# A change to a kernel

A Trainium2 kernel in Tile for eight cores. Each change is traced through the code before it is run; then its result is given, and at the end why.

## The inputs

From the reference program:

~~~python
D_MODEL = 1024
BATCH = 1
SEQ = 2048
DEPTH = 1
GRID_W = 64
CTX_LEN = 256
HEAD_DIM = 64
ATT_W = D_MODEL // 2
NA_HEADS = ATT_W // HEAD_DIM
NA_ROWS_MAX = 8
NA_COLS = 16
NA_QCOLS = 16
SG_W = D_MODEL // 4
SG_GROUPS = 4
SG_CHUNK = 128
CV_W = D_MODEL // 4
CV_GROUPS = 4
CV_KERNEL = 31
MIX_W = ATT_W + SG_W + CV_W
N_IN = 3 * ATT_W + 2 * SG_W + 2 * CV_W
D_FF = 256 * ((8 * D_MODEL // 3 + 255) // 256)
FFN_KERNEL = 3
EPS = 1e-6
NEG_INF = -1e30
kernel_name = "hybrid_natten_gmlp_conformer_dit"
_drawn_inputs = setup_float32
def setup_float32(seed: int = 0) -> dict:
    key = jax.random.key(0)
    ks = jax.random.split(key, 24)
    D = D_MODEL
    def n(k, shape, s):
        return jax.random.normal(k, shape, jnp.float32) * s
    return {
        "x": n(ks[0], (BATCH, SEQ, D), 1.0),
        "c": n(ks[1], (BATCH, D), 1.0),
        "ctx": n(ks[2], (BATCH, CTX_LEN, D), 1.0),
        "c_ctx": n(ks[3], (D,), 1.0),
        "ada_w": n(ks[4], (DEPTH, D, 6 * D), 0.5 * D ** -0.5),
        "ada_b": n(ks[5], (DEPTH, 6 * D), 0.02),
        "norm1_g": 1.0 + n(ks[6], (DEPTH, D), 0.05),
        "w_in": n(ks[7], (DEPTH, D, N_IN), D ** -0.5),
        "na_rpb": n(ks[8], (DEPTH, NA_HEADS, 2 * NA_ROWS_MAX - 1, 2 * NA_COLS - 1), 0.5),
        "sg_norm_g": 1.0 + n(ks[9], (DEPTH, SG_W), 0.05),
        "sg_norm_b": n(ks[10], (DEPTH, SG_W), 0.02),
        "sg_w": n(ks[11], (DEPTH, SG_GROUPS, SG_CHUNK, SG_CHUNK), SG_CHUNK ** -0.5),
        "sg_b": 1.0 + n(ks[12], (DEPTH, SG_GROUPS, SG_CHUNK), 0.1),
        "cv_w": n(ks[13], (DEPTH, CV_KERNEL, CV_W), CV_KERNEL ** -0.5),
        "cv_b": n(ks[14], (DEPTH, CV_W), 0.02),
        "cv_norm_g": 1.0 + n(ks[15], (DEPTH, CV_W), 0.05),
        "cv_norm_b": n(ks[16], (DEPTH, CV_W), 0.02),
        "w_out": n(ks[17], (DEPTH, MIX_W, D), MIX_W ** -0.5),
        "norm2_g": 1.0 + n(ks[18], (DEPTH, D), 0.05),
        "ffn_w_up": n(ks[19], (DEPTH, D, 2 * D_FF), D ** -0.5),
        "ffn_conv_w": n(ks[20], (DEPTH, FFN_KERNEL, D_FF), FFN_KERNEL ** -0.5),
        "ffn_conv_b": n(ks[21], (DEPTH, D_FF), 0.02),
        "ffn_w_down": n(ks[22], (DEPTH, D_FF, D), D_FF ** -0.5),
        "final_norm_g": 1.0 + n(ks[23], (D,), 0.05),
    }
def setup_float32(seed=0):
    import zlib
    import numpy as np
    out = dict(_drawn_inputs(seed))
    spreads = {}
    factors = {'ctx': 3.263,
     'norm1_g': 4.757,
     'na_rpb': 7.868,
     'sg_norm_g': 8.0,
     'sg_norm_b': 22.964,
     'sg_b': 5.053,
     'cv_b': 48.034,
     'cv_norm_g': 51.378,
     'cv_norm_b': 174.631,
     'norm2_g': 3.609,
     'ffn_conv_b': 26.999}
    for name, (base, spread) in spreads.items():
        noise = np.random.default_rng([zlib.crc32(name.encode()), seed]).standard_normal(out[name].shape)
        drawn = base * np.exp(spread * noise) if base else spread * noise
        out[name] = __import__('jax').numpy.asarray(drawn.astype(out[name].dtype))
    for name, factor in factors.items():
        out[name] = (out[name] * factor).astype(out[name].dtype)
    return out
def setup_inputs():
    return {k: jnp.asarray(v).astype(jnp.bfloat16) for k, v in setup_float32(0).items()}
~~~

## The kernel

This version passes the check below. Parts that the changes do not touch are left out, as marked.

~~~python
import contextlib
import numpy as np
import ml_dtypes
import concourse.bass as bass
import concourse.tile as tile
from concourse import mybir
from concourse.libnrt import (
    PhysicalAddress,
    get_dma_mask_from_physical,
    logical_to_physical_core_id,
)
F32 = mybir.dt.float32
BF = mybir.dt.bfloat16
ACT = mybir.ActivationFunctionType
ALU = mybir.AluOpType
AX = mybir.AxisListType
ALL = ("core_a", "core_b", "hbm")
NC8 = [list(range(8))]
HS = 664
def input_shard_spec():
    return {
        "ctx": (None, ALL, None),
    }
# ... lines 24 to 26 left out
        for rq in range(4):
# ... lines 28 to 36 left out
def _edge_table():
    e = np.ones((8, 128, 2), np.float32)
    e[0, :, 0] = 0.0
    e[7, :, 1] = 0.0
    return e
def _peer(arm, r):
    base = arm.logical - arm.logical % 8
    ph = logical_to_physical_core_id(base + r, arm.node_id_4, trn_type="TRN2")
    return PhysicalAddress.from_phys(ph, node_id=arm.node_id_4), get_dma_mask_from_physical(
        arm.pa.phys, ph
    )
def _pick(mask, n):
    es = [e for e in range(16) if mask >> e & 1][:n]
    assert len(es) == n, (hex(mask), n)
    return sum(1 << e for e in es)
def _two_masks(m1, m2):
    if bin(m1).count("1") <= bin(m2).count("1"):
        a = _pick(m1, 8)
        b = _pick(m2 & ~a, 8)
    else:
        b = _pick(m2, 8)
        a = _pick(m1 & ~b, 8)
    return a, b
def kernel(tc, ins, outs):
    nc = tc.nc
    sp, act, dve, pool, pe = nc.sync, nc.scalar, nc.vector, nc.gpsimd, nc.tensor
    out = outs[0]
    x2d = ins["x"][0]
    ENG = mybir.EngineType
    mask_d = nc.inline_tensor(_mask_table(), name="mask_tab")
    edge_d = nc.inline_tensor(_edge_table(), name="edge_tab")
    ident_d = nc.inline_tensor(np.eye(128).astype(ml_dtypes.bfloat16), name="ident_tab")
    tab_d = nc.dram_tensor("rpb_tab", [32 * (8 * HS + 1)], BF)
    outbuf = nc.dram_tensor("outbuf", [8, 256, 1024], BF)
    es = contextlib.ExitStack()
    with es:
        es.enter_context(tc.manual_schedule(engines={ENG.Pool, ENG.SP}))
        cp = es.enter_context(tc.sbuf_pool(name="const", bufs=1))
        AR = es.enter_context(tc.sbuf_pool(name="arena", bufs=1))
        tp = es.enter_context(tc.sbuf_pool(name="tmp", bufs=2))
        class Region:
            def __init__(self, base, size):
                self.cur, self.end = base, base + size
            def tile(self, shape, dt=BF, name="t"):
                n = int(np.prod(shape[1:])) * mybir.dt.size(dt)
                n = (n + 31) // 32 * 32
                off = self.cur
                self.cur += n
                assert self.cur <= self.end, (name, self.cur, self.end)
                return AR.tile(shape, dt, name=name, offset=off)
        def tmp(n=256, dt=F32):
            return tp.tile([128, 288], F32, tag="f", name="ftmp", bufs=7)[:, 0:n]
        K = 1024
        w_in = Region(0, 40 * K).tile([128, 8, 2560], BF, name="w_in")
        w_out = Region(40 * K, 16 * K).tile([128, 8, 1024], BF, name="w_out")
        diag = Region(64 * K, 16 * K).tile([128, 62, 128], BF, name="diag")
        ada2 = Region(80 * K, 8 * K).tile([128, 8, 512], BF, name="ada2")
        EA = Region(88 * K, 20 * K)
        A = Region(108 * K, 37 * K)
        mod_a1 = cp.tile([128, 8, 4], F32, name="mod_a1")
        mod_a2 = cp.tile([128, 8, 4], F32, name="mod_a2")
        kvc = cp.tile([128, 8, 8, 32], BF, name="kvc")
        kvprev = cp.tile([128, 2064], BF, name="kvprev")
        kvnext = cp.tile([128, 2064], BF, name="kvnext")
        eprev = cp.tile([128, 8], BF, name="eprev")
        enext = cp.tile([128, 8], BF, name="enext")
        cc = es.enter_context(
            tc.collective(
                replica_groups=NC8,
                shared_outs=[
                    mod_a1[:], mod_a2[:], kvc[:], kvprev[:], kvnext[:], eprev[:], enext[:],
                    outbuf[:, :, :],
# ... lines 109 to 112 left out
        s_m1, s_m2, s_kc, s_kv, s_e, s_o0, s_o1, s_o2 = cc.sems
        spid = sp.partition_id()
        rowsc = cp.tile([16, 128], BF, name="rowsc")
        rows0 = cp.tile([64, 128], BF, name="rows0")
        ident = cp.tile([128, 128], BF, name="ident")
# ... lines 118 to 120 left out
        xs = EA.tile([128, 2, 1024], BF, name="xs")
        xh = EA.tile([64, 1024], BF, name="xh")
        ada1 = EA.tile([128, 8, 256], BF, name="ada1")
        ada_src = ins["ada_w"][0].rearrange("(k p) c -> p k c", p=128)
        def load_x(j):
            sp.dma_start(out=xs[:, j, :], in_=x2d[bass.ds(spid * 256 + 128 * j, 128), :])
        def load_ada1(k):
            sp.dma_start(out=ada1[:, k : k + 4], in_=ada_src[:, k : k + 4, bass.ds(spid * 256, 256)])
# ... lines 129 to 132 left out
        sp.dma_start(out=xh[0:16], in_=x2d[bass.ds((spid * 256 + 2032) % 2048, 16), :])
        sp.dma_start(out=xh[16:32], in_=x2d[bass.ds((spid * 256 + 256) % 2048, 16), :])
        sp.dma_start(out=xh[32:64], in_=ins["ctx"][0])
        sp.dma_start(out=rows0[0:48], in_=ins["ada_b"][0].rearrange("(a b) -> a b", b=128))
        sp.dma_start(out=rows0[48:56], in_=ins["norm1_g"][0].rearrange("(a b) -> a b", b=128))
        sp.dma_start(out=rows0[56:64], in_=ins["norm2_g"][0].rearrange("(a b) -> a b", b=128))
        rows2 = cp.tile([62, 128], BF, name="rows2")
        sp.dma_start(out=rows2[:], in_=ins["cv_w"][0].rearrange("k (a b) -> (k a) b", b=128))
        tb = A.tile([8, HS], BF, name="tb")
# ... lines 142 to 145 left out
        win_src = ins["w_in"][0].rearrange("(k p) c -> p k c", p=128)
        def load_win(lo):
            for k in range(8):
                sp.dma_start(out=w_in[:, k, lo : lo + 512], in_=win_src[:, k, lo : lo + 512])
        load_win(512)
        load_win(1024)
        rows1 = cp.tile([102, 128], BF, name="rows1")
        sp.dma_start(out=rows1[0:2], in_=ins["cv_b"][0].rearrange("(a b) -> a b", b=128))
        sp.dma_start(out=rows1[2:4], in_=ins["cv_norm_g"][0].rearrange("(a b) -> a b", b=128))
        sp.dma_start(out=rows1[4:6], in_=ins["cv_norm_b"][0].rearrange("(a b) -> a b", b=128))
        sp.dma_start(out=rows1[6:28], in_=ins["ffn_conv_b"][0].rearrange("(a b) -> a b", b=128))
# ... lines 157 to 159 left out
        sp.dma_start(out=rows1[94:102], in_=ins["final_norm_g"][:].rearrange("(a b) -> a b", b=128))
        load_win(0)
        dve.tensor_scalar(out=tb[:], in0=tb[:], scalar1=-1.0, scalar2=None, op0=ALU.mult)
        sp.dma_start(
            out=bass.AP(tab_d, 0, [[HS, 8], [8 * HS + 1, 32], [1, HS]]),
            in_=tb[:].unsqueeze(1).broadcast_to([8, 32, HS]),
        )
        mask = A.tile([128, 2, 480], BF, name="mask")
        sp.dma_start(
            out=mask[:].rearrange("p a b -> p (a b)"),
            in_=mask_d[bass.ds(spid, 1), :, :].rearrange("o p c -> (o p) c"),
        )
        sgw = A.tile([128, 4, 128], BF, name="sgw")
        sp.dma_start(out=sgw[:], in_=ins["sg_w"][0].rearrange("g p q -> p g q"))
        load_win(1536)
        bias = A.tile([128, 8, 1216], BF, name="bias")
        def load_bias(half):
            for rq in range(4):
                off = 32 + (3 - rq) * 40 + (7 if half else 15)
                sp.dma_start(
                    out=bias[rq * 32 : rq * 32 + 32, :, half * 736 : half * 736 + 480],
                    in_=bass.AP(tab_d, off, [[8 * HS, 32], [HS, 8], [1, 480]]),
                )
        load_bias(0)
        sng = A.tile([128, 256], BF, name="sng")
        snb = A.tile([128, 256], BF, name="snb")
        sp.dma_start(out=sng[:], in_=ins["sg_norm_g"][0:1, :].partition_broadcast(128))
        sp.dma_start(out=snb[:], in_=ins["sg_norm_b"][0:1, :].partition_broadcast(128))
        edge = cp.tile([128, 2], F32, name="edge")
        sp.dma_start(out=edge[:], in_=edge_d[bass.ds(spid, 1), :, :].rearrange("o p c -> (o p) c"))
# ... lines 190 to 195 left out
        sgb = A.tile([128, 2, 128], BF, name="sgb")
# ... lines 197 to 207 left out
        def load_up(i):
            w = Region(up_off[i] * K, 8 * K).tile([128, 2, 8, 256], BF, name=f"w_up{i}")
            for s in (1, 0):
                for k in range(0, 8, 2):
                    sp.dma_start(
                        out=w[:, s, k : k + 2],
                        in_=up_src[:, k : k + 2, s * 2816 + i * 256 : s * 2816 + i * 256 + 256],
                    )
            w_up[i] = w
        load_up(0)
        eps = cp.tile([128, 1], F32, name="eps")
        dve.memset(eps[:], 1e-6)
        junk = cp.tile([128, 1], F32, name="junk")
        act.activation(junk[:], eps[:], ACT.Tanh)
        ones = cp.tile([128, 128], BF, name="ones")
        dve.memset(ones[:], 1.0)
        bd = cp.tile([128, 128], BF, name="bd")
# ... lines 225 to 227 left out
        nhalf = cp.tile([128, 1], F32, name="nhalf")
        dve.memset(nhalf[:], -0.5)
        onesf = cp.tile([128, 128], F32, name="onesf")
        dve.memset(onesf[:], 1.0)
        bd2 = cp.tile([128, 2], BF, name="bd2")
# ... lines 233 to 235 left out
        ss = cp.tile([128, 3], F32, name="ss")
# ... lines 237 to 239 left out
        def mm_tile(shape, dt=F32, name="mm"):
            return ps.tile(shape, dt, tag="a", name=name, bufs=8)
        colsc = cp.tile([128, 16], F32, name="colsc")
# ... lines 243 to 245 left out
        th = cp.tile([128, 16], F32, name="th")
# ... lines 247 to 250 left out
        cs = cp.tile([128, 8, 2], BF, name="cs")
# ... lines 252 to 263 left out
        mm1 = cp.tile([128, 4], F32, name="mm1")
        dve.tensor_copy(out=mm1[:], in_=pm[:])
        identf = cp.tile([128, 128], F32, name="identf")
        dve.tensor_copy(out=identf[:], in_=ident[:])
        xsq = EA.tile([128, 1024], BF, name="xsq")
        xsq2 = EA.tile([128, 1024], BF, name="xsq2")
# ... lines 270 to 278 left out
        rs1 = cp.tile([128, 3], F32, name="rs1")
        qz = cp.tile([128, 8, 256], BF, name="qz")
        pool.memset(qz[:], 0.0)
        inc = cc.remote_dma_broadcast_einops(
            mod_a1[:], mm1[:], remote_sem=s_m1, repeat="R p c -> S p R c"
        )
        cc.wait_inc(s_m1, inc, acquire=[mod_a1[:]])
        pool.tensor_tensor(out=rs1[:], in0=ss[:], in1=nhalf[:].broadcast_to([128, 3]), op=ALU.pow)
        pool.memset(bias[:, :, 480:736], 0.0)
        xT = cp.tile([128, 8, 320], BF, name="xT")
# ... lines 289 to 311 left out
        RSb = EA.tile([128, 320], BF, name="RSb")
        act.copy(RSb[:], prs[:])
        xnT = EA.tile([128, 8, 320], BF, name="xnT")
# ... lines 315 to 319 left out
        cols0 = cp.tile([128, 64], F32, name="cols0")
        p0 = mm_tile([128, 64], BF)
        pe.transpose(p0[:], rows0[:], ident[0:64, 0:64])
        dve.tensor_copy(out=cols0[:], in_=p0[:])
        mod1 = cp.tile([128, 16, 2], F32, name="mod1")
        dve.tensor_tensor(
            out=mod1[:], in0=mod_a1[:].rearrange("p r (i s) -> p (r i) s", s=2),
            in1=cols0[:, 0:16].unsqueeze(2).broadcast_to([128, 16, 2]), op=ALU.add,
        )
        A1 = cp.tile([128, 8, 2], F32, name="A1")
# ... lines 330 to 334 left out
        hT = A.tile([128, 8, 320], BF, name="hT")
        for k in range(8):
# ... lines 337 to 345 left out
            else:
# ... lines 347 to 349 left out
                )
        def winmm(p, col, lo, hi):
            for k in range(8):
                pe.matmul(
                    p, lhsT=w_in[:, k, col : col + 128], rhs=hT[:, k, lo:hi],
                    start=(k == 0), stop=(k == 7),
                )
        kvc_m = A.tile([128, 8, 32], BF, name="kvc_m")
# ... lines 358 to 361 left out
        inc = cc.remote_dma_broadcast_einops(
            kvc[:], kvc_m[:], remote_sem=s_kc, repeat="R p t c -> S p t R c"
        )
        cc.wait_inc(s_kc, inc, acquire=[kvc[:]])
        kvown = cp.tile([128, 2064], BF, name="kvown")
        dve.memset(kvown[:, 1024:2064], 1.0)
        def kof(t_):
            return t_[:, 0:1024].rearrange("p (t c) -> p t c", t=4)
        def vof(t_):
            return t_[:, 1024:2064].rearrange("p (j f) -> p j f", j=2)
# ... lines 372 to 389 left out
        def neighbours(sem, src_to_prev, dst_at_prev, src_to_next, dst_at_next):
            for arm in tc.SwitchCoreId([ENG.Pool], n=256):
                r = arm.logical % 8
                pp, m1 = _peer(arm, (r + 7) % 8)
                pn, m2 = _peer(arm, (r + 1) % 8)
                a, b = _two_masks(m1, m2)
                cc.remote_dma_fused(
                    [
                        bass.RemoteDMATransfer(
                            dma_engine_mask=a, srcs=[src_to_prev],
                            dsts=[bass.Dst(dst_at_prev, rid=pp.rid, pnc=pp.pnc, write_sem=sem.sem)],
                        ),
                        bass.RemoteDMATransfer(
                            dma_engine_mask=b, srcs=[src_to_next],
                            dsts=[bass.Dst(dst_at_next, rid=pn.rid, pnc=pn.pnc, write_sem=sem.sem)],
                        ),
                    ]
                )
        EB = Region(88 * K, 20 * K)
        PTs = [EB.tile([128, 8, 128], BF, name=f"PT{i}") for i in range(3)]
        Pb = []
        for half in range(2):
            for b in range(2):
                pb = EB.tile([128, 1024], BF, name=f"P{half}{b}")
                pool.memset(pb[:], 0.0)
                Pb.append(pb)
        neighbours(s_kv, kvown[:], kvnext[:], kvown[:], kvprev[:])
        cc.wait_inc(s_kv, 16, acquire=[kvprev[:], kvnext[:]])
        cols2 = cp.tile([128, 62], F32, name="cols2")
        p2 = mm_tile([128, 62], BF)
        pe.transpose(p2[:], rows2[:], ident[0:62, 0:62])
        dve.tensor_scalar(out=cols2[:], in0=p2[:], scalar1=0.5, scalar2=None, op0=ALU.mult)
        for i in range(62):
            dve.tensor_scalar(
                out=diag[:, i, :], in0=ident[:], scalar1=cols2[:, i : i + 1], scalar2=None,
                op0=ALU.mult,
            )
        for t in range(4):
            p = mm_tile([128, 256])
            winmm(p[:], t * 128, 0, 256)
            pq = p[:].rearrange("p (r a c) -> p a r c", a=2, c=32)
            qv = qz[:].rearrange("p h (a r c) -> p h a r c", a=2, c=32)
# ... lines 432 to 436 left out
        vc = cp.tile([128, 2, 520], BF, name="vc")
        dve.memset(vc[:], 1.0)
        kc_v = kvc[:].rearrange("p t r c -> p t (r c)")
        uT = A.tile([128, 2, 256], BF, name="uT")
# ... lines 441 to 444 left out
        vn = A.tile([128, 2, 256], BF, name="vn")
        for j in range(2):
# ... lines 447 to 454 left out
            st = tp.tile([128, 6], F32, name="st", bufs=2)
            dve.bn_stats(st[:], gv)
            ag = tp.tile([128, 2], F32, name="ag", bufs=2)
# ... lines 458 to 461 left out
            rv = tp.tile([128, 1], F32, name="rv", bufs=2)
            pool.tensor_tensor(out=rv[:], in0=ag[:, 1:2], in1=nhalf[:], op=ALU.pow)
            gb = tp.tile([128, 256], BF, name="gb", bufs=2)
# ... lines 465 to 478 left out
        for half in range(2):
# ... lines 480 to 486 left out
        cols1 = cp.tile([128, 102], F32, name="cols1")
# ... lines 488 to 490 left out
        wsT = A.tile([128, 4, 128], BF, name="wsT")
        p3 = mm_tile([128, 4, 128], BF)
        for g in range(4):
            pe.transpose(p3[:, g, :], sgw[:, g, :], ident[:])
        dve.tensor_copy(out=wsT[:], in_=p3[:])
        p1.close()
        p2x = es.enter_context(contextlib.ExitStack())
        ps2 = p2x.enter_context(tc.psum_pool(name="ps2", bufs=1, reuse_waits="tile"))
        mixT = cp.tile([128, 8, 256], BF, name="mixT")
        vs = [(vof(kvprev), 0), (vof(kvprev), 1), (vof(kvown), 0), (vof(kvown), 1),
              (vof(kvnext), 0), (vof(kvnext), 1), (vc, 0), (vc, 1)]
        oqs = {}
        def fill_tile(shape, dt=F32, name="fl"):
            return ps2.tile(shape, dt, tag="a", name=name, bufs=2)
        st_ = {}
        def unit_a(n):
# ... lines 507 to 510 left out
            S = ps2.tile([128, 1024], F32, tag="S", name="S", bufs=2)
# ... lines 512 to 519 left out
            mn = tp.tile([128, 1], F32, name="mn", bufs=4)
# ... lines 521 to 525 left out
            P = Pb[half * 2 + h % 2]
# ... lines 527 to 533 left out
        def unit_b(n):
            P = st_.pop(n)
            pT = ps2.tile([128, 8, 128], BF, tag="pT", name="pT", bufs=1)
            for i in range(8):
                pe.transpose(pT[:, i, :], P[:, i * 128 : i * 128 + 128], ident[:])
            PT = PTs[n % 3]
            if n % 8 in (2, 5, 7):
                act.copy(PT[:], pT[:])
            else:
                dve.tensor_copy(out=PT[:], in_=pT[:])
            st_[n] = PT
        def unit_c(n):
            half, h = n // 8, n % 8
            if h % 4 == 0:
                st_["oq"] = ps2.tile([128, 4, 65], F32, tag="oq", name="oq", bufs=1)
            oq = st_["oq"]
            PT = st_.pop(n)
# ... lines 551 to 556 left out
            if h % 4 == 3:
                att = tp.tile([128, 4, 64], BF, name="att", bufs=2)
                rc = tp.tile([128, 4], F32, name="rc", bufs=2)
# ... lines 560 to 580 left out
        hc = A.tile([128, 2, 288], BF, name="hc")
        yc = EB.tile([128, 2, 256], F32, name="yc")
        ycb = EB.tile([128, 2, 256], BF, name="ycb")
        fs = {}
        def f_gate(t):
            pg = fill_tile([128, 288])
            winmm(pg[:], 2304 + t * 128, 0, 288)
            sg_ = tmp(288)
            act.activation(sg_, pg[:], ACT.Tanh, scale=0.5)
            fs["sg"] = sg_
        def f_a(t):
            pa = fill_tile([128, 288])
            winmm(pa[:], 2048 + t * 128, 0, 288)
            sg_ = fs["sg"]
            for lo, hi, o in ((0, 256, 16), (256, 272, 0), (272, 288, 272)):
                dve.scalar_tensor_tensor(
                    out=hc[:, t, o : o + hi - lo], in0=sg_[:, lo:hi], scalar=1.0, in1=pa[:, lo:hi],
                    op0=ALU.add, op1=ALU.mult,
                )
            pool.tensor_scalar(
                out=hc[:, t, 0:16], in0=hc[:, t, 0:16], scalar1=edge[:, 0:1], scalar2=None,
                op0=ALU.mult,
            )
            pool.tensor_scalar(
                out=hc[:, t, 272:288], in0=hc[:, t, 272:288], scalar1=edge[:, 1:2], scalar2=None,
                op0=ALU.mult,
            )
        def f_conv(t, part):
            if part == 0:
                fs["cv"] = fill_tile([128, 256])
            p = fs["cv"]
            for i in range(part * 8, min(31, part * 8 + 8)):
                pe.matmul(
                    p[:], lhsT=diag[:, 2 * i + t, :], rhs=hc[:, t, 1 + i : 257 + i],
                    start=(i == 0), stop=(i == 30),
                )
            if part == 3:
                act.activation(yc[:, t, :], p[:], ACT.Identity, bias=cols1[:, t : t + 1])
                dve.tensor_copy(out=ycb[:, t, :], in_=yc[:, t, :])
        def f_mod2():
            pm2 = fill_tile([128, 4])
            for i in range(4):
                for k in range(8):
                    pe.matmul(
                        pm2[:, i : i + 1], lhsT=ada2[:, k, i * 128 : (i + 1) * 128],
                        rhs=cs[:, k, 0:1], start=(k == 0), stop=(k == 7),
                    )
            mm2 = cp.tile([128, 4], F32, name="mm2")
            dve.tensor_copy(out=mm2[:], in_=pm2[:])
            inc = cc.remote_dma_broadcast_einops(
                mod_a2[:], mm2[:], remote_sem=s_m2, repeat="R p c -> S p R c"
            )
            cc.wait_inc(s_m2, inc, acquire=[mod_a2[:]])
        def f_sgu(t):
            p = fill_tile([128, 2, 128])
            for j in range(2):
                for g in range(2):
                    pe.matmul(
                        p[g * 64 : g * 64 + 64, j, :],
                        lhsT=vn[:, j, (2 * t + g) * 64 : (2 * t + g) * 64 + 64],
                        rhs=wsT[:, 2 * t + g, :], start=True, stop=True,
                    )
            mx = tmp()
            dve.tensor_tensor(
                out=mx.rearrange("p (a b) -> p a b", a=2), in0=p[:],
                in1=sgb[:, t, :].unsqueeze(1).broadcast_to([128, 2, 128]), op=ALU.add,
            )
            pool.tensor_tensor(out=mixT[:, 4 + t, :], in0=mx, in1=uT[:, t, :], op=ALU.mult)
        def f_gln1():
            p = fill_tile([128, 2, 256])
            for t in range(2):
                pe.matmul(p[:, t, :], lhsT=bd[:], rhs=ycb[:, t, :], start=True, stop=True)
            dve.tensor_tensor(out=yc[:], in0=yc[:], in1=p[:], op=ALU.subtract)
            act.activation(ycb[:], yc[:], ACT.Square)
        def f_gln2():
            p = fill_tile([128, 4, 2])
            for t in range(2):
                for j in range(2):
                    pe.matmul(
                        p[:, 2 * t + j, :], lhsT=ycb[:, t, j * 128 : j * 128 + 128], rhs=bd2[:],
                        start=True, stop=True,
                    )
            vr = cp.tile([128, 8], F32, name="vr")
            dve.tensor_scalar(
                out=vr[:], in0=p[:].rearrange("p a b -> p (a b)"), scalar1=1e-6, scalar2=None,
                op0=ALU.add,
            )
            pool.tensor_tensor(out=vr[:], in0=vr[:], in1=nhalf[:].broadcast_to([128, 8]), op=ALU.pow)
            rsx = A.tile([128, 8, 64], BF, name="rsx")
            pool.tensor_copy(out=rsx[:], in_=vr[:].unsqueeze(2).broadcast_to([128, 8, 64]))
            fs["rsx"] = rsx[:].rearrange("p (a g) e -> p a (g e)", g=2)
        def f_gln3():
            p = fill_tile([128, 4, 128])
            for a in range(4):
                pe.matmul(p[:, a, :], lhsT=fs["rsx"][:, a, :], rhs=ident[:], start=True, stop=True)
            dve.tensor_tensor(
                out=yc[:].rearrange("p t c -> p (t c)"), in0=yc[:].rearrange("p t c -> p (t c)"),
                in1=p[:].rearrange("p a c -> p (a c)"), op=ALU.mult,
            )
            for t in range(2):
                pool.tensor_scalar(
                    out=yc[:, t, :], in0=yc[:, t, :], scalar1=cvh[:, t : 1 + t],
                    scalar2=cvh[:, 2 + t : 3 + t], op0=ALU.mult, op1=ALU.add,
                )
            tt = A.tile([128, 2, 256], BF, name="tt")
            act.activation(tt[:], yc[:], ACT.Tanh)
            dve.scalar_tensor_tensor(
                out=mixT[:, 6:8, :], in0=tt[:], scalar=1.0, in1=yc[:], op0=ALU.add, op1=ALU.mult
            )
        Breg = Region(88 * K, 57 * K)
        mod2 = cp.tile([128, 32], F32, name="mod2")
        A2 = cp.tile([128, 8], F32, name="A2")
        x1T = Region(145 * K, 8 * K).tile([128, 8, 256], F32, name="x1T")
        sq2 = Region(153 * K, 4 * K).tile([128, 8, 256], BF, name="sq2")
        cvh = cp.tile([128, 4], F32, name="cvh")
        dve.tensor_scalar(out=cvh[:], in0=cols1[:, 2:6], scalar1=0.5, scalar2=None, op0=ALU.mult)
        def f_mod2b():
            dve.tensor_tensor(
                out=mod2[:], in0=mod_a2[:].rearrange("p r c -> p (r c)"), in1=cols0[:, 16:48],
                op=ALU.add,
            )
            dve.scalar_tensor_tensor(
                out=A2[:], in0=mod2[:, 16:24], scalar=1.0, in1=cols0[:, 56:64], op0=ALU.add,
                op1=ALU.mult,
            )
        def hv(ap, half):
            return ap.rearrange("p (r a c) -> p a r c", a=2, c=32)[:, half]
        def hc_(ap):
            return ap.rearrange("p (r c) -> p r c", c=32)
        def wout(half, t, alloc):
            p = alloc([128, 128], name="W")
            for n, k in enumerate((4, 5, 6, 7, 0, 1, 2, 3)):
                pe.matmul(
                    p[:], lhsT=w_out[:, k, t * 128 : t * 128 + 128], rhs=hv(mixT[:, k, :], half),
                    start=(n == 0), stop=(n == 7),
                )
            dve.scalar_tensor_tensor(
                out=hv(x1T[:, t, :], half), in0=hc_(p[:]), scalar=mod2[:, t : t + 1],
                in1=hv(xT[:, t, 0:256], half), op0=ALU.mult, op1=ALU.add,
            )
            act.activation(
                hc_(sq2[:, t, half * 128 : half * 128 + 128]), hv(x1T[:, t, :], half), ACT.Square
            )
        fill = [
            lambda: f_gate(0), lambda: f_a(0), lambda: f_gate(1), lambda: f_a(1),
            lambda: f_conv(0, 0), lambda: f_conv(0, 1), lambda: f_conv(0, 2), lambda: f_conv(0, 3),
            lambda: f_mod2(),
            lambda: f_conv(1, 0), lambda: f_conv(1, 1), lambda: f_conv(1, 2), lambda: f_conv(1, 3),
            lambda: f_sgu(0), lambda: f_gln1(), lambda: f_sgu(1), lambda: f_gln2(),
            lambda: None, lambda: f_mod2b(), lambda: None, lambda: f_gln3(), lambda: None,
        ] + [lambda t=t: wout(0, t, fill_tile) for t in range(8)]
        fill = iter(fill)
        def nf():
            g = next(fill, None)
            if g is not None:
                g()
        unit_a(0)
# ... lines 738 to 751 left out
        act.activation(junk[:], eps[:], ACT.Silu)
        for i in range(1, 9):
            load_up(i)
        h2 = Breg.tile([128, 8, 258], BF, name="h2")
        hff = Breg.tile([128, 22, 256], BF, name="hff")
        dn_src = ins["ffn_w_down"][0].rearrange("(f p) c -> p f c", p=128)
        w_dn = {}
        def load_dn(i, reg):
            w = reg.tile([128, 2, 1024], BF, name=f"w_dn{i}")
            for f in range(2):
                sp.dma_start(out=w[:, f, :], in_=dn_src[:, 2 * i + f, :])
            w_dn[i] = w
        for i in range(10):
            load_dn(i, Breg)
        p3x = es.enter_context(contextlib.ExitStack())
        ps3 = p3x.enter_context(tc.psum_pool(name="ps3", bufs=8, reuse_waits="tile"))
        def pb_tile(shape, dt=F32, name="pb"):
            return ps3.tile(shape, dt, tag="a", name=name, bufs=8)
        def norm2(half):
            p = pb_tile([128, 1], name="N2")
            for t in range(8):
                pe.matmul(
                    p[:], lhsT=sq2[:, t, half * 128 : half * 128 + 128], rhs=ones[:, 0:1],
                    start=(t == 0), stop=(t == 7),
                )
            v2 = tp.tile([128, 1], F32, name="v2", bufs=2)
            dve.tensor_scalar(
                out=v2[:], in0=p[:], scalar1=1.0 / 1024, scalar2=1e-6, op0=ALU.mult, op1=ALU.add
            )
            pool.tensor_tensor(out=v2[:], in0=v2[:], in1=nhalf[:], op=ALU.pow)
            dg = tmp(128)
            dve.tensor_scalar(out=dg, in0=identf[:], scalar1=v2[:], scalar2=None, op0=ALU.mult)
            rs2 = pb_tile([128, 128], name="R2")
            pe.matmul(rs2[:], lhsT=onesf[:], rhs=dg, start=True, stop=True)
            for t in range(8):
                ht = tmp(128)
                dve.scalar_tensor_tensor(
                    out=hc_(ht), in0=hv(x1T[:, t, :], half), scalar=A2[:, t : t + 1],
                    in1=hc_(rs2[:]), op0=ALU.mult, op1=ALU.mult,
                )
                act.activation(
                    hv(h2[:, t, 1:257], half), hc_(ht), ACT.Identity, bias=mod2[:, 8 + t : 9 + t]
                )
        NU = 6
        Us = {}
        def up_half(half):
            for f in range(NU):
                if f % 2 == 0 and half == 0:
                    Us[f // 2] = pb_tile([128, 2, 256], name="U2")
                p = Us[f // 2]
                for k in range(8):
                    pe.matmul(
                        hv(p[:, f % 2, :], half),
                        lhsT=w_up[f // 2][:, 1, k, (f % 2) * 128 : (f % 2) * 128 + 128],
                        rhs=hv(h2[:, k, 1:257], half), start=(k == 0), stop=(k == 7),
                    )
        for t in range(8):
            wout(1, t, pb_tile)
        norm2(0)
        norm2(1)
        esrc = cp.tile([128, 2, 8], BF, name="esrc")
        dve.tensor_copy(out=esrc[:, 0, :], in_=h2[:, :, 1])
        dve.tensor_copy(out=esrc[:, 1, :], in_=h2[:, :, 256])
        neighbours(s_e, esrc[:, 0, :], enext[:], esrc[:, 1, :], eprev[:])
        cc.wait_inc(s_e, 16, acquire=[eprev[:], enext[:]])
        for i in range(9, 11):
            load_up(i)
# ... lines 819 to 827 left out
        for f in range(22):
            w = w_up[f // 2]
            cw = (f % 2) * 128
            if f < NU:
                U = Us[f // 2][:, f % 2, :]
            else:
                Ut = pb_tile([128, 256], name="U")
                U = Ut[:]
# ... lines 836 to 840 left out
            G = pb_tile([128, 258], name="G")
# ... lines 842 to 851 left out
            for kk in (1, 2):
                dve.scalar_tensor_tensor(
                    out=t0, in0=G[:, kk : kk + 256],
                    scalar=cols1[:, 28 + 22 * kk + f : 29 + 22 * kk + f], in1=t0, op0=ALU.mult,
                    op1=ALU.add,
                )
            s0 = tmp()
            act.activation(s0, t0, ACT.Silu)
            dve.tensor_tensor(out=hff[:, f, :], in0=U, in1=s0, op=ALU.mult)
        act.activation(junk[:], eps[:], ACT.Sqrt)
        RS = Region(153 * K, 4 * K)
        so = [s_o0, s_o1, s_o2]
        for q, (o, n) in enumerate(((0, 128), (128, 64), (192, 64))):
            pss = pb_tile([128, 1], name="pss")
            pt = pb_tile([128, 1024], BF, name="ptr")
            Ds = {}
            def down(t, lo, hi):
                if lo == 0:
                    Ds[t] = pb_tile([128, 128], name="D")
                for f in range(lo, hi):
                    pe.matmul(
                        Ds[t][:, 0:n], lhsT=w_dn[f // 2][:, f % 2, t * 128 : t * 128 + 128],
                        rhs=hff[:, f, o : o + n], start=(f == 0), stop=(f == 21),
                    )
            def post_a(t):
# ... lines 877 to 881 left out
                sqo = tp.tile([128, 128], BF, name="sqo", bufs=3)
                act.activation(sqo[:, 0:n], x2, ACT.Square)
                xg = tp.tile([128, 128], BF, name="xg", bufs=3)
# ... lines 885 to 889 left out
            def post_b(t):
                sqo, xg = Ds.pop(t)
                pe.transpose(pt[0:n, t * 128 : t * 128 + 128], xg[:, 0:n], ident[:])
                pe.matmul(
                    pss[0:n, :], lhsT=sqo[:, 0:n], rhs=ones[:, 0:1], start=(t == 0), stop=(t == 7)
                )
# ... lines 896 to 904 left out
            rso = tp.tile([128, 1], F32, name="rso", bufs=2)
            act.activation(rso[0:n], pss[0:n], ACT.Sqrt, bias=eps[0:n], scale=1.0 / 1024)
            dve.reciprocal(rso[0:n], rso[0:n])
            ob = RS.tile([128, 1024], BF, name="ob") if q < 2 else Region(4 * K, 2 * K).tile([128, 1024], BF, name="ob2")
# ... lines 909 to 912 left out
            for arm in tc.SwitchCoreId([ENG.Pool], n=256):
                r = arm.logical % 8
                if r == 0:
                    tot = 0
                    for s in range(1, 8):
                        tot += bin(_peer(arm, s)[1]).count("1")
                    cc.wait_inc(so[q], tot, acquire=[outbuf[1:8, o : o + n, :]])
                else:
                    pa_, m = _peer(arm, 0)
# ... lines 922 to 941 left out
~~~

## The check

Each version is built for the chip and then run in the instruction-level simulator with its race detector on. The run must end, and the outputs must be finite and agree with the reference within bounds. A version can fail by a data race, a semaphore race, a deadlock, NaN or inf, wrong values, a read of memory that it has not written, or a refusal by the build. The simulator fills memory that was never written with NaN and refuses most reads of bytes that still belong to an earlier tile. Tile gives a tile its slot at its first write; tiles of one tag take their slots in the order in which the code first writes them, while other ready work may be reordered; a deadlock over slots is found when the kernel is built. The race detector takes semaphore waits and drains, with what follows from them, as order. Queue order serves between TensorE's matmuls and transposes, except in the row-tile case below; on another engine it does not order a compute instruction's write after an earlier compute instruction's read, whatever the distance. It also counts as data races, when nothing orders them, two engines on one PSUM bank and 32-partition quadrant, reads included; two matmuls from different row tiles of one tiling mode into one bank and quadrant; and two Pool instructions in which different Q7 cores both read or both write the same 16 partitions, the cores being counted from each operand's start partition. A wait on an engine's compute instruction covers its earlier compute instructions. Most reads of SBUF or PSUM bytes last written under another tensor's name are refused, padding included.

## Change 1, to the kernel above

~~~diff
--- before.py
+++ after.py
@@ -85,7 +85,7 @@
                 assert self.cur <= self.end, (name, self.cur, self.end)
                 return AR.tile(shape, dt, name=name, offset=off)
         def tmp(n=256, dt=F32):
-            return tp.tile([128, 288], F32, tag="f", name="ftmp", bufs=7)[:, 0:n]
+            return tp.tile([128, 288], F32, tag="f", name="ftmp", bufs=6)[:, 0:n]
         K = 1024
         w_in = Region(0, 40 * K).tile([128, 8, 2560], BF, name="w_in")
         w_out = Region(40 * K, 16 * K).tile([128, 8, 1024], BF, name="w_out")
@@ -148,7 +148,28 @@
             for k in range(8):
                 sp.dma_start(out=w_in[:, k, lo : lo + 512], in_=win_src[:, k, lo : lo + 512])
         load_win(512)
+        dve.tensor_scalar(out=tb[:], in0=tb[:], scalar1=-1.0, scalar2=None, op0=ALU.mult)
+        sp.dma_start(
+            out=bass.AP(tab_d, 0, [[HS, 8], [8 * HS + 1, 32], [1, HS]]),
+            in_=tb[:].unsqueeze(1).broadcast_to([8, 32, HS]),
+        )
         load_win(1024)
+        mask = A.tile([128, 2, 480], BF, name="mask")
+        sp.dma_start(
+            out=mask[:].rearrange("p a b -> p (a b)"),
+            in_=mask_d[bass.ds(spid, 1), :, :].rearrange("o p c -> (o p) c"),
+        )
+        bias = A.tile([128, 8, 1216], BF, name="bias")
+        def load_bias(half):
+            for rq in range(4):
+                off = 32 + (3 - rq) * 40 + (7 if half else 15)
+                sp.dma_start(
+                    out=bias[rq * 32 : rq * 32 + 32, :, half * 736 : half * 736 + 480],
+                    in_=bass.AP(tab_d, off, [[8 * HS, 32], [HS, 8], [1, 480]]),
+                )
+        load_bias(0)
+        load_win(0)
+        load_win(1536)
         rows1 = cp.tile([102, 128], BF, name="rows1")
         sp.dma_start(out=rows1[0:2], in_=ins["cv_b"][0].rearrange("(a b) -> a b", b=128))
         sp.dma_start(out=rows1[2:4], in_=ins["cv_norm_g"][0].rearrange("(a b) -> a b", b=128))
@@ -158,29 +179,8 @@
             out=rows1[28:94], in_=ins["ffn_conv_w"][0].rearrange("k (a b) -> (k a) b", b=128)
         )
         sp.dma_start(out=rows1[94:102], in_=ins["final_norm_g"][:].rearrange("(a b) -> a b", b=128))
-        load_win(0)
-        dve.tensor_scalar(out=tb[:], in0=tb[:], scalar1=-1.0, scalar2=None, op0=ALU.mult)
-        sp.dma_start(
-            out=bass.AP(tab_d, 0, [[HS, 8], [8 * HS + 1, 32], [1, HS]]),
-            in_=tb[:].unsqueeze(1).broadcast_to([8, 32, HS]),
-        )
-        mask = A.tile([128, 2, 480], BF, name="mask")
-        sp.dma_start(
-            out=mask[:].rearrange("p a b -> p (a b)"),
-            in_=mask_d[bass.ds(spid, 1), :, :].rearrange("o p c -> (o p) c"),
-        )
         sgw = A.tile([128, 4, 128], BF, name="sgw")
         sp.dma_start(out=sgw[:], in_=ins["sg_w"][0].rearrange("g p q -> p g q"))
-        load_win(1536)
-        bias = A.tile([128, 8, 1216], BF, name="bias")
-        def load_bias(half):
-            for rq in range(4):
-                off = 32 + (3 - rq) * 40 + (7 if half else 15)
-                sp.dma_start(
-                    out=bias[rq * 32 : rq * 32 + 32, :, half * 736 : half * 736 + 480],
-                    in_=bass.AP(tab_d, off, [[8 * HS, 32], [HS, 8], [1, 480]]),
-                )
-        load_bias(0)
         sng = A.tile([128, 256], BF, name="sng")
         snb = A.tile([128, 256], BF, name="snb")
         sp.dma_start(out=sng[:], in_=ins["sg_norm_g"][0:1, :].partition_broadcast(128))
@@ -321,6 +321,10 @@
         p0 = mm_tile([128, 64], BF)
         pe.transpose(p0[:], rows0[:], ident[0:64, 0:64])
         dve.tensor_copy(out=cols0[:], in_=p0[:])
+        cols2 = cp.tile([128, 62], F32, name="cols2")
+        p2 = mm_tile([128, 62], BF)
+        pe.transpose(p2[:], rows2[:], ident[0:62, 0:62])
+        dve.tensor_scalar(out=cols2[:], in0=p2[:], scalar1=0.5, scalar2=None, op0=ALU.mult)
         mod1 = cp.tile([128, 16, 2], F32, name="mod1")
         dve.tensor_tensor(
             out=mod1[:], in0=mod_a1[:].rearrange("p r (i s) -> p (r i) s", s=2),
@@ -387,6 +391,11 @@
             i_ = p[:].rearrange("p (h e) -> p h e", e=64)
             dve.tensor_copy(out=o_[:, 0:4, 0:64], in_=i_[:, 0:4])
             act.copy(o_[:, 4:8, 0:64], i_[:, 4:8])
+        for i in range(62):
+            dve.tensor_scalar(
+                out=diag[:, i, :], in0=ident[:], scalar1=cols2[:, i : i + 1], scalar2=None,
+                op0=ALU.mult,
+            )
         def neighbours(sem, src_to_prev, dst_at_prev, src_to_next, dst_at_next):
             for arm in tc.SwitchCoreId([ENG.Pool], n=256):
                 r = arm.logical % 8
@@ -415,15 +424,6 @@
                 Pb.append(pb)
         neighbours(s_kv, kvown[:], kvnext[:], kvown[:], kvprev[:])
         cc.wait_inc(s_kv, 16, acquire=[kvprev[:], kvnext[:]])
-        cols2 = cp.tile([128, 62], F32, name="cols2")
-        p2 = mm_tile([128, 62], BF)
-        pe.transpose(p2[:], rows2[:], ident[0:62, 0:62])
-        dve.tensor_scalar(out=cols2[:], in0=p2[:], scalar1=0.5, scalar2=None, op0=ALU.mult)
-        for i in range(62):
-            dve.tensor_scalar(
-                out=diag[:, i, :], in0=ident[:], scalar1=cols2[:, i : i + 1], scalar2=None,
-                op0=ALU.mult,
-            )
         for t in range(4):
             p = mm_tile([128, 256])
             winmm(p[:], t * 128, 0, 256)
@@ -493,6 +493,49 @@
         for g in range(4):
             pe.transpose(p3[:, g, :], sgw[:, g, :], ident[:])
         dve.tensor_copy(out=wsT[:], in_=p3[:])
+        hc = A.tile([128, 2, 288], BF, name="hc")
+        fs = {}
+        def f_gate(t):
+            pg = mm_tile([128, 288])
+            winmm(pg[:], 2304 + t * 128, 0, 288)
+            sg_ = tmp(288)
+            act.activation(sg_, pg[:], ACT.Tanh, scale=0.5)
+            fs["sg"] = sg_
+        def f_a(t):
+            pa = mm_tile([128, 288])
+            winmm(pa[:], 2048 + t * 128, 0, 288)
+            sg_ = fs["sg"]
+            for lo, hi, o in ((0, 256, 16), (256, 272, 0), (272, 288, 272)):
+                dve.scalar_tensor_tensor(
+                    out=hc[:, t, o : o + hi - lo], in0=sg_[:, lo:hi], scalar=1.0, in1=pa[:, lo:hi],
+                    op0=ALU.add, op1=ALU.mult,
+                )
+            pool.tensor_scalar(
+                out=hc[:, t, 0:16], in0=hc[:, t, 0:16], scalar1=edge[:, 0:1], scalar2=None,
+                op0=ALU.mult,
+            )
+            pool.tensor_scalar(
+                out=hc[:, t, 272:288], in0=hc[:, t, 272:288], scalar1=edge[:, 1:2], scalar2=None,
+                op0=ALU.mult,
+            )
+        def f_mod2():
+            pm2 = mm_tile([128, 4])
+            for i in range(4):
+                for k in range(8):
+                    pe.matmul(
+                        pm2[:, i : i + 1], lhsT=ada2[:, k, i * 128 : (i + 1) * 128],
+                        rhs=cs[:, k, 0:1], start=(k == 0), stop=(k == 7),
+                    )
+            mm2 = cp.tile([128, 4], F32, name="mm2")
+            dve.tensor_copy(out=mm2[:], in_=pm2[:])
+            inc = cc.remote_dma_broadcast_einops(
+                mod_a2[:], mm2[:], remote_sem=s_m2, repeat="R p c -> S p R c"
+            )
+            cc.wait_inc(s_m2, inc, acquire=[mod_a2[:]])
+        for t in range(2):
+            f_gate(t)
+            f_a(t)
+        f_mod2()
         p1.close()
         p2x = es.enter_context(contextlib.ExitStack())
         ps2 = p2x.enter_context(tc.psum_pool(name="ps2", bufs=1, reuse_waits="tile"))
@@ -578,33 +621,8 @@
                 ],
                 pA[:].rearrange("p t (r c) -> p t r c", c=32),
             )
-        hc = A.tile([128, 2, 288], BF, name="hc")
         yc = EB.tile([128, 2, 256], F32, name="yc")
         ycb = EB.tile([128, 2, 256], BF, name="ycb")
-        fs = {}
-        def f_gate(t):
-            pg = fill_tile([128, 288])
-            winmm(pg[:], 2304 + t * 128, 0, 288)
-            sg_ = tmp(288)
-            act.activation(sg_, pg[:], ACT.Tanh, scale=0.5)
-            fs["sg"] = sg_
-        def f_a(t):
-            pa = fill_tile([128, 288])
-            winmm(pa[:], 2048 + t * 128, 0, 288)
-            sg_ = fs["sg"]
-            for lo, hi, o in ((0, 256, 16), (256, 272, 0), (272, 288, 272)):
-                dve.scalar_tensor_tensor(
-                    out=hc[:, t, o : o + hi - lo], in0=sg_[:, lo:hi], scalar=1.0, in1=pa[:, lo:hi],
-                    op0=ALU.add, op1=ALU.mult,
-                )
-            pool.tensor_scalar(
-                out=hc[:, t, 0:16], in0=hc[:, t, 0:16], scalar1=edge[:, 0:1], scalar2=None,
-                op0=ALU.mult,
-            )
-            pool.tensor_scalar(
-                out=hc[:, t, 272:288], in0=hc[:, t, 272:288], scalar1=edge[:, 1:2], scalar2=None,
-                op0=ALU.mult,
-            )
         def f_conv(t, part):
             if part == 0:
                 fs["cv"] = fill_tile([128, 256])
@@ -617,20 +635,6 @@
             if part == 3:
                 act.activation(yc[:, t, :], p[:], ACT.Identity, bias=cols1[:, t : t + 1])
                 dve.tensor_copy(out=ycb[:, t, :], in_=yc[:, t, :])
-        def f_mod2():
-            pm2 = fill_tile([128, 4])
-            for i in range(4):
-                for k in range(8):
-                    pe.matmul(
-                        pm2[:, i : i + 1], lhsT=ada2[:, k, i * 128 : (i + 1) * 128],
-                        rhs=cs[:, k, 0:1], start=(k == 0), stop=(k == 7),
-                    )
-            mm2 = cp.tile([128, 4], F32, name="mm2")
-            dve.tensor_copy(out=mm2[:], in_=pm2[:])
-            inc = cc.remote_dma_broadcast_einops(
-                mod_a2[:], mm2[:], remote_sem=s_m2, repeat="R p c -> S p R c"
-            )
-            cc.wait_inc(s_m2, inc, acquire=[mod_a2[:]])
         def f_sgu(t):
             p = fill_tile([128, 2, 128])
             for j in range(2):
@@ -721,14 +725,44 @@
             act.activation(
                 hc_(sq2[:, t, half * 128 : half * 128 + 128]), hv(x1T[:, t, :], half), ACT.Square
             )
+        h2 = Region(157 * K, 5 * K).tile([128, 8, 258], BF, name="h2")
+        def norm2_a(half, alloc):
+            p = alloc([128, 1], name="N2")
+            for t in range(8):
+                pe.matmul(
+                    p[:], lhsT=sq2[:, t, half * 128 : half * 128 + 128], rhs=ones[:, 0:1],
+                    start=(t == 0), stop=(t == 7),
+                )
+            v2 = tp.tile([128, 1], F32, name="v2", bufs=2)
+            dve.tensor_scalar(
+                out=v2[:], in0=p[:], scalar1=1.0 / 1024, scalar2=1e-6, op0=ALU.mult, op1=ALU.add
+            )
+            pool.tensor_tensor(out=v2[:], in0=v2[:], in1=nhalf[:], op=ALU.pow)
+            fs["v2"] = v2
+        def norm2_b(half, alloc):
+            dg = tmp(128)
+            dve.tensor_scalar(out=dg, in0=identf[:], scalar1=fs["v2"][:], scalar2=None, op0=ALU.mult)
+            rs2 = alloc([128, 128], name="R2")
+            pe.matmul(rs2[:], lhsT=onesf[:], rhs=dg, start=True, stop=True)
+            for t in range(8):
+                ht = tmp(128)
+                dve.scalar_tensor_tensor(
+                    out=hc_(ht), in0=hv(x1T[:, t, :], half), scalar=A2[:, t : t + 1],
+                    in1=hc_(rs2[:]), op0=ALU.mult, op1=ALU.mult,
+                )
+                act.activation(
+                    hv(h2[:, t, 1:257], half), hc_(ht), ACT.Identity, bias=mod2[:, 8 + t : 9 + t]
+                )
         fill = [
-            lambda: f_gate(0), lambda: f_a(0), lambda: f_gate(1), lambda: f_a(1),
             lambda: f_conv(0, 0), lambda: f_conv(0, 1), lambda: f_conv(0, 2), lambda: f_conv(0, 3),
-            lambda: f_mod2(),
+            lambda: f_sgu(0),
             lambda: f_conv(1, 0), lambda: f_conv(1, 1), lambda: f_conv(1, 2), lambda: f_conv(1, 3),
-            lambda: f_sgu(0), lambda: f_gln1(), lambda: f_sgu(1), lambda: f_gln2(),
-            lambda: None, lambda: f_mod2b(), lambda: None, lambda: f_gln3(), lambda: None,
-        ] + [lambda t=t: wout(0, t, fill_tile) for t in range(8)]
+            lambda: f_sgu(1), lambda: f_gln1(), lambda: f_mod2b(), lambda: f_gln2(),
+            lambda: None, lambda: None, lambda: f_gln3(), lambda: None, lambda: None,
+        ] + [lambda t=t: wout(0, t, fill_tile) for t in range(8)] + [
+            lambda: None, lambda: norm2_a(0, fill_tile), lambda: None,
+            lambda: norm2_b(0, fill_tile),
+        ]
         fill = iter(fill)
         def nf():
             g = next(fill, None)
@@ -749,10 +783,8 @@
         for g in fill:
             g()
         p2x.close()
-        act.activation(junk[:], eps[:], ACT.Silu)
         for i in range(1, 9):
             load_up(i)
-        h2 = Breg.tile([128, 8, 258], BF, name="h2")
         hff = Breg.tile([128, 22, 256], BF, name="hff")
         dn_src = ins["ffn_w_down"][0].rearrange("(f p) c -> p f c", p=128)
         w_dn = {}
@@ -767,31 +799,6 @@
         ps3 = p3x.enter_context(tc.psum_pool(name="ps3", bufs=8, reuse_waits="tile"))
         def pb_tile(shape, dt=F32, name="pb"):
             return ps3.tile(shape, dt, tag="a", name=name, bufs=8)
-        def norm2(half):
-            p = pb_tile([128, 1], name="N2")
-            for t in range(8):
-                pe.matmul(
-                    p[:], lhsT=sq2[:, t, half * 128 : half * 128 + 128], rhs=ones[:, 0:1],
-                    start=(t == 0), stop=(t == 7),
-                )
-            v2 = tp.tile([128, 1], F32, name="v2", bufs=2)
-            dve.tensor_scalar(
-                out=v2[:], in0=p[:], scalar1=1.0 / 1024, scalar2=1e-6, op0=ALU.mult, op1=ALU.add
-            )
-            pool.tensor_tensor(out=v2[:], in0=v2[:], in1=nhalf[:], op=ALU.pow)
-            dg = tmp(128)
-            dve.tensor_scalar(out=dg, in0=identf[:], scalar1=v2[:], scalar2=None, op0=ALU.mult)
-            rs2 = pb_tile([128, 128], name="R2")
-            pe.matmul(rs2[:], lhsT=onesf[:], rhs=dg, start=True, stop=True)
-            for t in range(8):
-                ht = tmp(128)
-                dve.scalar_tensor_tensor(
-                    out=hc_(ht), in0=hv(x1T[:, t, :], half), scalar=A2[:, t : t + 1],
-                    in1=hc_(rs2[:]), op0=ALU.mult, op1=ALU.mult,
-                )
-                act.activation(
-                    hv(h2[:, t, 1:257], half), hc_(ht), ACT.Identity, bias=mod2[:, 8 + t : 9 + t]
-                )
         NU = 6
         Us = {}
         def up_half(half):
@@ -807,8 +814,9 @@
                     )
         for t in range(8):
             wout(1, t, pb_tile)
-        norm2(0)
-        norm2(1)
+        act.activation(junk[:], sq2[:, 7, 128:129], ACT.Silu)
+        norm2_a(1, pb_tile)
+        norm2_b(1, pb_tile)
         esrc = cp.tile([128, 2, 8], BF, name="esrc")
         dve.tensor_copy(out=esrc[:, 0, :], in_=h2[:, :, 1])
         dve.tensor_copy(out=esrc[:, 1, :], in_=h2[:, :, 256])
@@ -858,7 +866,8 @@
             s0 = tmp()
             act.activation(s0, t0, ACT.Silu)
             dve.tensor_tensor(out=hff[:, f, :], in0=U, in1=s0, op=ALU.mult)
-        act.activation(junk[:], eps[:], ACT.Sqrt)
+        act.activation(junk[:], hff[:, 21, 0:1], ACT.Square)
+        act.activation(junk[:], junk[:], ACT.Sqrt)
         RS = Region(153 * K, 4 * K)
         so = [s_o0, s_o1, s_o2]
         for q, (o, n) in enumerate(((0, 128), (128, 64), (192, 64))):
~~~

### Trace

1. Hunks in order:
- `tmp`: tag "f" goes from 7 slots to 6.
- Loads: the negation of `tb`, the `tab_d` write, `mask`, `bias`, `load_bias(0)`, `load_win(0)` and `load_win(1536)` move up. Offsets inside region A shift.
- `cols2`/`p2` move to just after `cols0`.
- The 62 `diag` writes move before `neighbours`.
- `hc`, `fs`, `f_gate`, `f_a`, `f_mod2` move before `p1.close()`. They take PSUM from `mm_tile` and are called at once, so the `s_m2` wait comes earlier.
- `h2` moves from Breg to 157K. `norm2` becomes `norm2_a`/`norm2_b` with an allocator; half 0 goes into `fill`, which is reordered.
- Breg loses `h2`, so `hff` and `w_dn` shift.
- The junk Silu and Sqrt activations get new inputs.

2. Space. `h2` takes 8·258·2 = 4128 bytes, inside its 5K region. The arena now ends at 157·1024 + 4128 = 164896.
Const pool, 32-byte padded: `mod_a1`, `mod_a2` 256; `kvc` 4096; `kvprev`, `kvnext`, `kvown` 12384; `eprev`, `enext` 64; `rowsc`, `rows0`, `ident`, `rows1`, `rows2` 1280; `ones`, `bd` 512; `onesf`, `identf` 1024; `qz` 4096; `xT` 5120; `vc` 2080; `mixT` 4096; `cols0`, `cols1`, `cols2` 928; `mod1`, `mod2` 256; `colsc`, `th`, `A1` 192; fourteen small tiles (`edge`, `eps`, `junk`, `nhalf`, `bd2`, `ss`, `cs`, `mm1`, `rs1`, `mm2`, `vr`, `A2`, `cvh`, `esrc`) 448. The sum is 36832.
Tmp: "f" 6·1152 = 6912; `st`, `ag`, `rv`, `rc`, `v2`, `rso` 384; `mn` 128; `gb`, `att` 2048; `sqo`, `xg` 1536. The sum is 11008.
Total 212736. The Trainium skill's SBUF page gives about 208 KiB usable, 212992 bytes. The printed tiles fit with about 100 bytes spare; seven "f" slots would have gone over by about 1,000. Whether a left-out line holds another tile is not shown.

3. Region A, 37888 bytes: `tb` 1344, `mask` 1920, `bias` 19456, `sgw` 1024, `sng`/`snb`/`sgb` 1536, `hT` 5120, `kvc_m` 512, `uT`/`vn`/`wsT` 3072, `hc` 1152, `rsx`/`tt` 2048. Total 37184, so the assertion holds. EB holds 6144 + 8192 + 2048 + 1024 = 17408 of 20480. Breg now holds 11264 + 40960 = 52224 of 58368.

4. Does six slots of "f" deadlock? Tiles of the tag are first written in code order. Printed uses: `f_gate` to `f_a` holds one; `f_sgu` one; `norm2_b` writes `dg`, `rs2` consumes it, then eight `ht`, each freed by its `act.activation`. The seventh tile of that run, `ht` 5, waits for `dg`, which the earlier matmul releases. The eighth waits for `ht` 0, released by an Identity activation that needs no later tile. In the f loop, `t0` and `s0` are two per trip. No printed consumer lies behind more than six writes; uses in left-out lines cannot be counted.

5. Is `tb` complete when negated? Its load can only sit in the lines left out between `tb = A.tile` and `win_src`. The old lines 157 to 159, partly visible as hunk context, belong to `rows1`. The `tab_d` write still follows the negation in code, and `load_bias(0)` follows the `tab_d` write. The DMA page warns that queue position does not order a DMA after an earlier one's writes, so the read of `tab_d` needs a completion wait. Tile derives it from the same write-then-read pair on one tensor, now with nine DMAs between rather than many more. On SP the sequence waits on DVE, whose negation needs only the `tb` load ahead of it; there is no cycle.

6. `cols2`: `rows2` is loaded by SP much earlier and `ident` serves the preceding `p0` transpose. `p2` is bf16, 62 columns, an even count, so the paired-word transpose rule is met. `diag[:, i, :]` for i = 0, 30, 61 is written by DVE before `f_conv` reads `2*i + t`, at most 61. The region 64K to 80K is refilled only by later `load_up` calls; the `up_off` table is left out.

7. `f_gate(0)` at its new place: `winmm` reads `w_in` columns 2304 to 2431 and `hT`; t = 1 reads 2432 to 2559. That needs a load of 2048 to 2560, among SP lines left out before this point. The PSUM tile is 288·4 = 1152 bytes, one bank. `fs["sg"]` is consumed by `f_a(t)` before the next gate replaces it. The three DVE writes cover `hc` 16 to 271, 0 to 15 and 272 to 287: all 288 columns. Pool then scales both edges, with every operand in SBUF and starting at partition 0, so the core mapping agrees.

8. `f_mod2`: four column groups run one after another in one bank. Each later `start` clears bits, not data, and no group is still open, so finished columns survive. Could the earlier `s_m2` wait hang? Every core's Pool order is s_m1, s_kc, s_kv, s_m2, s_e. The broadcast needs `mm2`, from `ada2` and `cs`, neither of which depends on a later Pool operation. The send precedes the wait on every core, which closes the question. `mod_a2` has no other writer, and `f_mod2b` follows in code.

9. The fill list. Old: 22 entries, then eight `wout`. New: 4 + 1 + 4 + 4 + 5 = 18, eight `wout`, then four, again 30 in total. `wout(0, 0)` thus moves from index 22 to 18. It reads `mixT` 0 to 3 of half 0, written by attention units of the first half. Could it now precede them in code? The `nf()` calls are in the left-out loop, so the position is not decidable from printed lines. Within the list, `f_gln1` follows both `f_conv(·, 3)`, and `f_gln2`, `f_gln3` and `f_mod2b` all come before `wout`. `fs["cv"]` is never crossed by another fill allocation during its four parts.

10. `norm2_a(0)` runs after all eight `wout(0, t)`, so `sq2` columns 0 to 127 are written. `fs["v2"]` is consumed by `norm2_b(0)` before `norm2_a(1)` replaces it. The pow on Pool is on SBUF `v2`; PSUM is read by DVE only. The `fill_tile` signature accepts `name`. PSUM in ps2 stays at 4 + 1 + 1 + 2 = 8 banks. `A2` and `mod2` come from `f_mod2b`.

11. `h2` at 157K to 161.03K: `sq2` and `RS` end at 157K and Breg ends at 145K. No printed region overlaps it. Columns 1 to 256 are covered by the two halves; columns 0 and 257 are filled in left-out lines after the `s_e` wait, and `esrc` reads only columns 1 and 256. `hff` and `w_dn` now lie at shifted bytes over old EA, EB and A tiles, all last used earlier in code, so Tile's release waits cover their first writes.

12. The junk operations: Silu reads `sq2[:, 7, 128:129]`, written by `wout(1, 7)`. Square reads `hff[:, 21, 0:1]`, written on the last trip. Sqrt reads the square, which is non-negative. The ACT read of `junk` just written is a tracked tile dependency. All three are finite, and `junk` feeds no output.

13. Weighing: no printed line gives a fault. The tightest point is space, with about 100 bytes left, which the drop to six slots makes fit. The riskiest new access is `wout(0, 0)` four entries earlier, whose timing is not visible. For half 0's norm, `h2` and `sq2`, the closing line is `lambda: norm2_a(0, fill_tile)` placed after all eight `wout`. The version is expected to pass.

Verdict before the run: it passes the check (chance of passing: 77 in 100).

### Result

The version passed the check.

## Why change 1 passed

A near version read memory that it had not written, or went out of bounds:

~~~text
concourse.bass_interp.WorkerFailure: Worker process crashed during simulation: 1 (exit code 1), 2 (exit code 1), 3 (exit code 1), 4 (exit code 1), 5 (exit code 1), 6 (exit code 1), 7 (exit code 1), 8 (exit code 1)
Worker 1 raised RuntimeError: Attempt to read data for sbuf tensor sq2_1095 (id: 96) accessed memory that's uninitialized
(The other workers' errors are in this exception's `raised`, and on stderr.)
~~~

From that version to this one:

~~~diff
--- before.py
+++ after.py
@@ -784,5 +784,4 @@
             g()
         p2x.close()
-        act.activation(junk[:], sq2[:, 7, 128:129], ACT.Silu)
         for i in range(1, 9):
             load_up(i)
@@ -816,4 +815,5 @@
         for t in range(8):
             wout(1, t, pb_tile)
+        act.activation(junk[:], sq2[:, 7, 128:129], ACT.Silu)
         norm2_a(1, pb_tile)
         norm2_b(1, pb_tile)
~~~

The change gives the junk Silu a real operand, `sq2[:, 7, 128:129]`, where the passing kernel read `eps[:]`, filled by `dve.memset`. Column 128 belongs to half 1. `wout` writes `sq2[:, t, half * 128 : half * 128 + 128]`, so the eight `wout(0, t, fill_tile)` entries fill columns 0 to 127 only, and column 128 of row 7 has one printed writer, `wout(1, 7, pb_tile)`.

The activation stands directly after `for t in range(8): wout(1, t, pb_tile)`. The write therefore comes first in code, and Tile makes the read depend on it.

The near version has the same activation just after `p2x.close()`, before that loop. The two differ only in that line's place. Its message names `sq2_1095` as uninitialized. It does not name the reading instruction, but this Silu is the only line whose place differs, and the other printed readers are sound in both versions: `norm2_a(0, fill_tile)` reads columns already written and `norm2_a(1, pb_tile)` follows the writes.

The deciding rule comes from the code's order and the message: a dependency can reach only a write traced before the read. The later `norm2_a(1, pb_tile)` reads columns 128 to 255 under the same protection. Discarding the result in `junk` does not excuse the read.

On a chip. No chip run of this version is shown, and a pass in the simulator leaves that open.

The trace in hindsight. The forecast was right. Step 12 decided it: it names `wout(1, 7)` as writer of the column that Silu reads, though step 13 ranks another access, `wout(0, 0)`, as the riskiest.

Step 5 is false in "rather than many more": the old order had ten DMAs between the `tab_d` write and `load_bias(0)` (`mask`, `sgw`, eight of `load_win(1536)`), against nine now.

Step 8 is false in "The send precedes the wait on every core, which closes the question": `cc.wait_inc` by default executes nothing and holds no engine; later accesses of `mod_a2` wait.

Steps 2, 4, 6, 7, 9 and 11 leaned on left-out lines. The pass settles that the space, the six slots and the earlier `wout(0, 0)` are acceptable to the checker.

To carry over. When a dummy activation is given a real operand to pin its place, find which loop trip and half write the exact columns it reads, and check that this write stands earlier in the code, even if the result is discarded.
